# A change to a kernel

A Trainium2 kernel in raw Bass. Each change is traced through the code before it is run; then its result is given, and at the end why.

## The inputs

From the reference program:

~~~python
D_MODEL = 1024
BATCH = 1
SEQ = 256
DEPTH = 2
HEAD_DIM = 64
A_HEADS = D_MODEL // 256
B_HEADS = D_MODEL // 256
C_HEADS = D_MODEL // 128
A_WIDTH = A_HEADS * HEAD_DIM
B_WIDTH = B_HEADS * HEAD_DIM
C_WIDTH = C_HEADS * HEAD_DIM
D_MIX = A_WIDTH + B_WIDTH + C_WIDTH
CHUNK = 128
LN_EPS = 1e-5
RW_DECAY_LORA = 64
RW_A_LORA = 64
RW_GATE_LORA = 128
GN_EPS = 64e-5
C_KV_GROUPS = 2
C_Q_PER_GROUP = C_HEADS // C_KV_GROUPS
C_KV_WIDTH = C_KV_GROUPS * HEAD_DIM
CMP_BLOCK = 32
CMP_STRIDE = 16
CMP_HIDDEN = 2 * HEAD_DIM
SLC_BLOCK = 64
SLC_TOPK = 16
WINDOW = 512
Q_BLOCK = 128
NEG_INF = -1e30
FORCE = 1e4
ROPE_THETA = 500000.0
ROPE_DIM = HEAD_DIM // 4
D_FF = 2816
N_EXPERTS = 8
TOP_K = 2
PLE_DIM = 256
RMS_EPS = 1e-6
N_DENSE = (DEPTH + 1) // 2
N_MOE = DEPTH // 2
A_SIZES = (A_WIDTH, A_WIDTH)
B_SIZES = (B_WIDTH, B_WIDTH, B_WIDTH, RW_DECAY_LORA, RW_A_LORA, RW_GATE_LORA)
C_SIZES = (C_WIDTH,) + (C_KV_WIDTH,) * 6 + (3 * C_HEADS,)
A_COLS = 2 * A_WIDTH
N_MIXERS = 4
def setup_inputs(seed=0):
    out = dict(first_inputs(seed))
    for name, value in second_inputs(seed + 1).items():
        if name != "x":
            out[name + "_2"] = value
    return out
def setup_inputs(seed=0):
    import zlib
    import numpy as np
    out = dict(_drawn_inputs(seed))
    spreads = {}
    factors = {'router_b': 2.801,
     'ada_b_2': 3.617,
     'fox_fb_2': 28.376,
     'pool_scale_2': 3.31,
     'ret_gn_g_2': 3.85,
     'conv_b_2': 8.0,
     'conv_ln_g_2': 3.672,
     'conv_ln_b_2': 42.986}
    for name, (base, spread) in spreads.items():
        noise = np.random.default_rng([zlib.crc32(name.encode()), seed]).standard_normal(out[name].shape)
        drawn = base * np.exp(spread * noise) if base else spread * noise
        out[name] = __import__('jax').numpy.asarray(drawn.astype(out[name].dtype))
    for name, factor in factors.items():
        out[name] = (out[name] * factor).astype(out[name].dtype)
    return out
~~~

## The kernel

This version passes the check below. Parts that the changes do not touch are left out, as marked.

~~~python
import contextlib
import math
import numpy as np
import concourse.bass as bass
from concourse import mybir
from concourse.mybir import EngineType
F32 = mybir.dt.float32
I32 = mybir.dt.int32
ALU = mybir.AluOpType
ACT = mybir.ActivationFunctionType
AXX = mybir.AxisListType.X
WORKERS = (EngineType.PE, EngineType.Activation, EngineType.DVE)
P = 128
SEQ, D = 256, 1024
NT = SEQ // P
KD = D // P
HD = 64
FF = 2816
FB = FF // P
NE = 8
SLOT = 3072
ADA_TILES = 16
NSLOT = 11
NWALK = 4
COLS = SLOT // KD
DIN1, DIN2 = 2840, 2564
NEG = -1e30
# ... lines 28 to 33 stand in the diff
    def __init__(self, nc):
        self.nc, self.counting, self.sems, self.value = nc, True, {}, {}
    def sem(self, key):
        if key not in self.sems:
            self.sems[key] = self.nc.alloc_semaphore(key)
        return self.sems[key]
class Queue:
    def __init__(self, book, q, name, ordered):
        self.book, self.q, self.name, self.ordered = book, q, name, ordered
        self.again()
    def again(self):
        self.count, self.met, self.before, self.key = {}, {}, None, f"start_{self.name}"
        self.ins, self.unsignalled = None, False
    def part(self, stage):
        self.close()
        self.key = f"{stage}_{self.name}"
    def until(self, sem, value):
        if self.met.get(sem, 0) < value:
            self.met[sem] = value
            if not self.book.counting:
                self.q.wait_ge(self.book.sem(sem), value)
    def wait_ge(self, *signals):
        self.close()
        if not self.book.counting:
            for s in signals:
                self.until(*self.book.value[s])
# ... lines 60 to 69 left out
    def then_inc(self, signal):
        assert self.unsignalled
        self.unsignalled = False
        n = self.count[self.key] = self.count.get(self.key, 0) + 1
        if not self.book.counting:
            self.ins.then_inc(self.book.sem(self.key), 1)
            assert signal is None or self.book.value[signal] == (self.key, n), signal
        elif signal is not None:
            assert signal not in self.book.value, signal
            self.book.value[signal] = (self.key, n)
        self.before = (self.key, n)
    def load(self, dst, src, into, signal):
        self.close()
        key = f"landed_{into}"
        n = self.count[key] = self.count.get(key, 0) + 16
        if self.book.counting:
            self.book.value[signal] = (key, n)
        else:
            self.q.dma_start(dst, src).then_inc(self.book.sem(key), 16)
    def apart(self):
        self.close()
        self.met, self.before = {}, None
class Carve:
    def __init__(self, mem, at=0):
        self.mem, self.at, self.size = mem, at, mem.shape[1]
    def __call__(self, *dims):
        n = math.prod(dims)
        ap = self.mem[:, self.at:self.at + n]
        self.at += n
        assert self.at <= self.size, (self.at, self.size)
        if len(dims) == 2:
            ap = ap.rearrange("p (a b) -> p a b", a=dims[0])
        elif len(dims) == 3:
            ap = ap.rearrange("p (a b c) -> p a b c", a=dims[0], b=dims[1])
        elif len(dims) == 4:
            ap = ap.rearrange("p (a b c d) -> p a b c d", a=dims[0], b=dims[1], c=dims[2])
        return ap
def spread(ap, axis, n):
    ap = ap.unsqueeze(axis)
    shape = list(ap.shape)
    shape[axis] = n
    return ap.to_broadcast(shape)
def fields(table, at=0):
    out = {}
    for name, width in table:
# ... lines 115 to 117 left out
def const_arrays():
# ... lines 119 to 121 left out
    both, one, two = {}, {}, {}
    both["ident"] = (s == t)
    both["tri"] = (s <= t)
    diag = np.where(t <= s, 0.0, NEG)
    both["causal"] = np.concatenate([diag, np.zeros((P, P)), diag], 1)
# ... lines 127 to 132 stand in the diff
    one["tri64"] = (s <= t) & same
    one["shift"] = (t == s + 1)
    one["carry"] = (s == P - 1) & (t == 0)
# ... lines 136 to 158 left out
def const_places():
    both, one, two = const_arrays()
    places, shared = fields([(k, v.shape[1]) for k, v in both.items()])
# ... lines 162 to 172 left out
def build(nc, d):
    V, S, T, G = nc.vector, nc.scalar, nc.tensor, nc.gpsimd
    book = Book(nc)
    pe, dve, act = Queue(book, T, "pe", False), Queue(book, V, "dve", True), Queue(book, S, "act", True)
    sp, pool = Queue(book, nc.sync, "sp", False), Queue(book, G, "pool", False)
    queues = (pe, dve, act, sp, pool)
    def sb(name, n, dt=F32):
        return nc.alloc_sbuf_tensor(name, [P, n], dt)[:, :]
    places, shared_width, width1, width2 = const_places()
    h = sb("residual", NT * D).rearrange("p (i n) -> p i n", i=NT)
    xn_flat = sb("natural", NT * D)
    xn = xn_flat.rearrange("p (i n) -> p i n", i=NT)
    xt_flat = sb("transposed", KD * SEQ)
    xt = xt_flat.rearrange("p (k t) -> p k t", k=KD)
    zbuf = sb("z", NT * DIN1)
    cst = sb("constants", max(width1, width2))
# ... lines 189 to 191 left out
    gates_flat = sb("gates2", 2 * D)
    gates2 = gates_flat.rearrange("p (g n) -> p g n", g=2)
    cols = sb("layer_cols", 2 * 96).rearrange("p (l n) -> p l n", l=2)
# ... lines 195 to 201 stand in the diff
    cact, gains = mods[:, 112:112 + KD], mods[:, 96:112]
    z1 = zbuf[:, 0:NT * DIN1].rearrange("p (i n) -> p i n", i=NT)
# ... lines 204 to 211 left out
    def C(name):
        at, n = places[name]
        return cst[:, at:at + n]
    def stats(n):
        return stat[:, 64 + 48 * n:112 + 48 * n]
    def column(l, name):
        at, n = col_at[name]
        return cols[:, l, at:at + n]
    def slot(n):
        return ring[:, n, :]
# ... lines 222 to 228 left out
        at, n = small1[name]
        return slot(SMALL_SLOT)[:, at:at + n]
    def r1(name):
        at, n = rows1[name]
        return slot(ROWS_SLOT)[:, at:at + n]
    def s2(name):
        at, n = small2[name]
        return slot(SMALL2_SLOT)[:, at:at + n]
    def mm(out, stationary, moving, start=True, stop=True):
        return pe(T.matmul, out, stationary, moving, start=start, stop=stop)
    def turn(b, col, src):
        return pe(T.transpose, ps[:, b, col:col + P], src, C("ident"))
    def bank(b, **split):
        return ps[:, b, :].rearrange(f"p ({' '.join(split)} t) -> p {' '.join(split)} t", **split)
# ... lines 243 to 268 left out
            dve(V.tensor_scalar, diag[:, i, :], C("ident"), stat[:, i:i + 1], None, ALU.mult).then_inc(f"{s}.diag{i}")
# ... lines 270 to 351 left out
    def dve_add_residual(i, q, src):
        dve(V.tensor_tensor, h[:, i, q * 512:(q + 1) * 512], h[:, i, q * 512:(q + 1) * 512], src, ALU.add)
# ... lines 354 to 392 left out
        _, a, k, _ = rope_buffers(e)
# ... lines 394 to 398 left out
        _, _, k, _ = rope_buffers(e)
# ... lines 400 to 403 left out
        _, _, k, _ = rope_buffers(e)
# ... lines 405 to 540 left out
        for at in (ZC + 768, ZC + 1024):
# ... lines 542 to 558 left out
        act(S.copy, at_kT, bank(6, a=2)).then_inc(f"at.kT{l}")
# ... lines 560 to 577 left out
        src = bank(6 + i, a=4)
        lo = 1 if i == 0 else 0
# ... lines 580 to 663 left out
        act(S.copy, at_pct, bank(6, a=4)).then_inc(f"at.pct{l}")
# ... lines 665 to 688 left out
        n, per, _, _ = at_scores(ty, i)
# ... lines 690 to 699 left out
        n, per, _, s8g = at_scores(ty, i)
# ... lines 701 to 741 left out
        b, at = 2 + (2 * c + i) % 3, slice(512 * c, 512 * c + 512)
# ... lines 743 to 751 left out
        b, at = 2 + (2 * c + i) % 3, slice(512 * c, 512 * c + 512)
# ... lines 753 to 773 left out
        act(S.copy, rw_loT, bank(2, c=2)).then_inc(f"rw.loT{l}")
# ... lines 775 to 835 left out
        act(S.activation, rw_wn, cum, ACT.Exp, scale=-1.0)
# ... lines 837 to 848 left out
    RW_TURNS = [("kp", rw_kp, rw_pr[:, :, :, 0, :], 2), ("kq", rw_kq, rw_qT.rearrange("p a (i t) -> p a i t", i=NT), 3),
# ... lines 850 to 852 left out
        name, src, _, b = RW_TURNS[e]
# ... lines 854 to 866 left out
        name, _, dst, b = RW_TURNS[e]
        act.wait_ge(f"rw.turn{name}{l}")
        act(S.copy, dst, bank(b, a=2, i=NT)).then_inc(f"rw.{name}T{l}")
# ... lines 870 to 875 left out
        for n, src in enumerate((rw_qT, rw_hT)):
# ... lines 877 to 892 left out
        dve(V.tensor_tensor, rw_invT, spread(C("ident"), 1, 8), rw_lev, ALU.subtract).then_inc(f"rw.first{l}")
# ... lines 894 to 994 left out
        act(S.copy, rw_gT, bank(2, a=2)).then_inc(f"rw.gT{l}")
# ... lines 996 to 1086 left out
    fw = Carve(zbuf)
# ... lines 1088 to 1097 left out
        for half in range(2):
# ... lines 1099 to 1151 left out
        for part in range(2):
            act.load(ada_half[n % 2][part], d["ada"][ada][n][:, part * HALF_W:(part + 1) * HALF_W], f"ada{n % 2}", f"{s}.ada{n}")
    def dve_ada_sum(s, n):
        dve.part("ada")
        dve.wait_ge(f"{s}.ada{n}")
        if n:
            dve.wait_ge(f"{s}.up{n + 2}")
        for k in range(KD):
            row = ada_half[n % 2][k // 4].rearrange("p (k n) -> p k n", k=4)[:, k % 4, :]
# ... lines 1161 to 1177 left out
    def sp_ff(s, tiles, first, slot_free):
        for j in range(FB):
            if j < NSLOT:
                sp.wait_ge(*slot_free[j])
# ... lines 1182 to 1196 stand in the diff
        pe.then_inc("route.logits")
        pe.wait_ge("route.selected")
        mm(ps[:, 5, 0:NE], C("tri"), ro_sel[:, 0, :])
        mm(ps[:, 5, NE:2 * NE], C("tri"), ro_sel[:, 1, :], True, False)
        mm(ps[:, 5, NE:2 * NE], C("ones"), ro_sel[:, 0, :], False, True)
# ... lines 1202 to 1455 stand in the diff
        V.wait_ge(book.sem("all_added"), 4)
        V.memset(stat[:, 8:9], 0.0).then_inc(book.sem("moe_end_dve"), 1)
# ... lines 1458 to 1462 left out
    def pe_ple(l):
# ... lines 1464 to 1466 left out
        for n in range(6):
            c, i, at, width = ple_columns(n)
# ... lines 1469 to 1471 left out
            if c == 0:
                pe.wait_ge(f"{s}.xt{i}")
# ... lines 1474 to 1481 left out
            pe.then_inc(f"{s}.up{n}")
    def act_ple(l):
        s = f"ple{l}"
        act.part("ple")
        for n in range(6):
            _, i, _, width = ple_columns(n)
# ... lines 1488 to 1490 left out
            act(S.activation, pl_sg[:, i, 0:width], ps[:, 4 + n % 2, 0:width], ACT.Sigmoid).then_inc(f"{s}.sig{n}")
    def dve_ple(l):
        s = f"ple{l}"
        dve.part("ple")
        for n in range(6):
            _, i, at, width = ple_columns(n)
            dve.wait_ge(f"{s}.sig{n}", f"{s}.up{n}")
            dve(V.tensor_tensor, pl_sg[:, i, 0:width], pl_sg[:, i, 0:width], ps[:, 6 + n % 2, 0:width], ALU.mult).then_inc(f"{s}.mul{n}")
            dve(V.tensor_tensor, h[:, i, at:at + width], h[:, i, at:at + width], pl_sg[:, i, 0:width], ALU.add).then_inc(f"{s}.add{n}")
# ... lines 1500 to 1513 left out
        for e, (at, name) in enumerate(((8, "g_mix"), (32, "g_ffn"))):
# ... lines 1515 to 1520 left out
        for g, at in enumerate((16, 40)):
# ... lines 1522 to 1582 left out
        dve(V.tensor_copy, cf_y, bank(2, i=2)).then_inc(f"cf.y{l}")
# ... lines 1584 to 1611 left out
        src = bank(3 + which, a=2, i=NT)
# ... lines 1613 to 1625 left out
        act(S.activation, fx_e1, fx_e1, ACT.Exp, scale=-1.0).then_inc(f"fx.exp{l}")
# ... lines 1627 to 1667 left out
        n, _ = fx_scores(i)
# ... lines 1669 to 1724 left out
        act(S.copy, po_dT, bank(5, a=2)).then_inc(f"po.dT{l}")
# ... lines 1726 to 1751 left out
        at = 1540 + 256 * which
# ... lines 1753 to 1791 left out
        dve(V.tensor_copy, re_o, bank(6, i=2))
# ... lines 1793 to 1818 left out
    def dve_residual(s, after, which=None):
# ... lines 1820 to 2097 left out
    def slots_after_mixers1(l):
        done = (*outs1(l), "rope.ready1")
        return [(f"mix{l}.out11",), (f"mix{l}.used1",), (f"rw.out{l}",), (*outs1(l), f"at.blocks{l}")] + [done] * 7
# ... lines 2101 to 2216 left out
    def sp_mixers2(l, free):
# ... lines 2218 to 2222 left out
        sp.wait_ge(*free[SMALL2_SLOT])
# ... lines 2224 to 2226 left out
        for t in range(3):
            sp.wait_ge(*free[t])
# ... lines 2229 to 2237 left out
    def dve_final(s, parts, out, signal):
        dve.wait_ge(f"{s}.gain")
        for i in range(NT):
# ... lines 2241 to 2244 left out
            for q in range(2):
                at = slice(q * 512, (q + 1) * 512)
                dve(V.scalar_tensor_tensor, out=out[:, i, at], in0=h[:, i, at], scalar=stat[:, i:i + 1],
                    in1=slot(FINAL_SLOT)[:, at], op0=ALU.mult, op1=ALU.mult).then_inc(f"{signal}{i}{q}")
    def sp_final(s, n, free):
        sp.wait_ge(free)
        sp.load(slot(FINAL_SLOT)[:, 0:D], d["g_final"][n:n + 1].to_broadcast([P, D]), f"slot{FINAL_SLOT}", f"{s}.gain")
    def sp_program():
# ... lines 2253 to 2256 left out
        after = [(f"ffn0.down{NSLOT + n}",) for n in range(NSLOT - 1)] + [("ffn0.out11",)]
        sp_ple(0, after)
        sp_mixers1(1, [("ple0.up5",), ("ple0.gate1",), ("ple0.gate3",), ("ple0.gate5",)])
# ... lines 2260 to 2266 stand in the diff
        sp_ff("ffnb0", d["ffn2"], 0, slots_after_mixers2(0))
        after = [(f"ffnb0.down{NSLOT + n}",) for n in range(NSLOT - 1)] + [("ffnb0.out11",)]
        sp_mixers2(1, after)
# ... lines 2270 to 2275 left out
    def pe_first():
# ... lines 2277 to 2283 left out
        pe.wait_ge("route.most")
    def pe_second():
        pe.wait_ge("moe.done")
# ... lines 2287 to 2291 left out
    def act_first():
# ... lines 2293 to 2299 left out
        act.wait_ge("route.most")
    def act_second():
        act.wait_ge("moe.done")
# ... lines 2303 to 2309 left out
    def dve_first():
        dve(V.memset, stat[:, 13:14], 1.0).then_inc("one")
        dve_mixers1(0)
        dve.wait_ge("c.silu")
        dve_ff("ffn0", 0)
        dve_residual("ffn0", "ple0")
        dve_norm("ple0")
        dve_scale_xt("ple0", column(0, "g_ple"))
# ... lines 2318 to 2323 stand in the diff
        dve_norm("ple1")
        dve_scale_xt("ple1", column(1, "g_ple"))
        dve_ple(1)
# ... lines 2327 to 2337 left out
    def gathered():
# ... lines 2339 to 2348 left out
    for counting in (True, False):
        book.counting = counting
        for q in queues:
            q.again()
        first()
        apart()
        if counting:
            gathered()
        else:
            most = nc.values_load(most_i[0:1, 0:1], engines=WORKERS, min_val=0, max_val=SEQ)
            with nc.If(most <= P):
                gathered()
                apart()
            with nc.Else():
                everywhere()
# ... lines 2364 to 2366 left out
def column_tiles(w, cols=COLS):
    L, _, n = w.shape
# ... lines 2369 to 2374 left out
def row_tiles(w):
    L = w.shape[0]
    out = np.zeros((L, 3, P, 3, D), np.float32)
    blocks = w.reshape(L, KD, P, D)
# ... lines 2379 to 2381 left out
def ffn_tiles(w1, w3, w2):
    E = w1.shape[0]
    out = np.empty((E, FB, P, 3, D), np.float32)
    for e, w in enumerate((w1, w3)):
# ... lines 2386 to 2391 stand in the diff
    return np.concatenate([np.asarray(values[n], np.float32).reshape(2, P, w) for n, w in table], axis=2)
def pack_rows(table, values):
    return np.concatenate([values[n].reshape(2, w) for n, w in table], axis=1)
def lay_out(a):
    both, one, two = const_arrays()
# ... lines 2397 to 2399 left out
    gates = w_in[:, :, zc + 1280:].reshape(2, D, 2, 4, 3).transpose(0, 1, 4, 3, 2).reshape(2, D, 24)
# ... lines 2401 to 2433 left out
    return {
        "const1": np.concatenate(list(both.values()) + list(one.values()), 1), "const2": np.concatenate(list(two.values()), 1),
        "x": a["x"].reshape(NT, P, D).transpose(1, 0, 2),
        "pos": np.concatenate([tokens(a["positions"]), tokens(a["positions_2"])], 1),
# ... lines 2438 to 2444 stand in the diff
        "ffn2": ffn_tiles(a["ffn_w1_2"], a["ffn_w3_2"], a["ffn_w2_2"]),
    }
def kernel(**inputs):
# ... lines 2448 to 2461 left out
~~~

## The check

Each version is built for the chip and then run in the instruction-level simulator with its race detector on. The run must end, and the outputs must be finite and agree with the reference within bounds. A version can fail by a data race, a semaphore race, a deadlock, NaN or inf, wrong values, a read of memory that it has not written, or a refusal by the build. The simulator fills memory that was never written with NaN and refuses most reads of bytes that still belong to an earlier tile. The race detector takes semaphore waits and drains, with what follows from them, as order. Queue order serves between TensorE's matmuls and transposes, except in the row-tile case below; on another engine it does not order a compute instruction's write after an earlier compute instruction's read, whatever the distance. It also counts as data races, when nothing orders them, two engines on one PSUM bank and 32-partition quadrant, reads included; two matmuls from different row tiles of one tiling mode into one bank and quadrant; and two Pool instructions in which different Q7 cores both read or both write the same 16 partitions, the cores being counted from each operand's start partition. A wait on an engine's compute instruction covers its earlier compute instructions. Most reads of SBUF or PSUM bytes last written under another tensor's name are refused, padding included.

## Change 1, to the kernel above

~~~diff
--- before.py
+++ after.py
@@ -28,6 +28,7 @@
 NCMP = (SEQ - 32) // 16 + 1
 POOLW = (2, 4, 8, 16)
 CONVW = 31
+RANK_AT = (None, 5, 0, 6, 1, 2, 3, 4)
 TILES1 = -(-DIN1 // COLS)
 TILES2 = -(-DIN2 // COLS)
 class Book:
@@ -127,6 +128,8 @@
     both["ones"] = np.ones((P, P))
     both["before"] = np.broadcast_to((np.arange(8)[None, :] < np.arange(8)[:, None]).reshape(1, 64), (P, 64))
     both["slots"] = np.broadcast_to(np.arange(P)[None, :], (P, P))
+    both["ranks"] = np.broadcast_to(np.array(RANK_AT[1:])[None], (P, NE - 1))
+    both["room"] = np.broadcast_to(np.array([(0, 32, 32, 32, 32, 64, 64)[r] for r in RANK_AT[1:]])[None], (P, NE - 1))
     both["inv1"] = np.broadcast_to((1.0 / (f(500000.0) ** (np.arange(0, 16, 2, dtype=f) / f(16)))).astype(f)[None], (P, 8))
     both["inv2"] = np.broadcast_to((f(10000.0) ** (-np.arange(32, dtype=f) / f(32))).astype(f)[None], (P, 32))
     same = (s // 64 == t // 64)
@@ -195,7 +198,8 @@
     mods = sb("modulation", 2 * 48 + 16 + KD)
     posi = nc.alloc_sbuf_tensor("posi", [P, 2 * NT], I32)[:, :]
     most_i = nc.alloc_sbuf_tensor("most_tokens", [P, 1], I32)[:, :]
-    route_mem = sb("routing", 3 * NT * NE + 2 * NT * (NE + 1))
+    order_i = nc.alloc_sbuf_tensor("order", [P, NE], I32)[:, :]
+    route_mem = sb("routing", 5 * NT * NE)
     ring = nc.alloc_sbuf_tensor("ring", [P, NSLOT, SLOT], F32)[:, :, :]
     work = ring.rearrange("p s n -> p (s n)")[:, NWALK * SLOT:]
     ps = nc.alloc_psum_tensor("ps", [P, 8, 512], F32)[:, :, :]
@@ -1182,15 +1186,59 @@
             else:
                 sp.wait_ge(f"{s}.down{j - NSLOT}")
             sp.load(slot(j % NSLOT), tiles[first + j], f"slot{j % NSLOT}", f"{s}.block{j}")
+    NPIECE, RING_PIECES = FB // 2, 5
+    PIECE_HOME = [1, 2, 3, 4, 0]
+    CAP = [P if rank is None else (P, 96, 96, 96, 96, 64, 64)[rank] for rank in RANK_AT]
+    pieces = ring.rearrange("p s n -> p (s n)")[:, 0:RING_PIECES * 2 * SLOT].rearrange("p (s n) -> p s n", s=RING_PIECES)
+    def piece(n):
+        return pieces[:, PIECE_HOME[n % RING_PIECES], :]
+    def piece_up(n, half, k, block, blocks):
+        at = 2 * D * half + 2 * P * k + (block % 2) * P
+        return piece(n)[:, at:at + blocks * P]
+    def piece_down(n, block, q):
+        at = 4 * D + (block % 2) * D + q * 512
+        return piece(n)[:, at:at + 512]
+    def wave_jobs(cap):
+        if cap == P:
+            return [[(0, P, 0, 2 * p, 2)] for p in range(NPIECE)]
+        if cap == 64:
+            waves = [[(64 * g, 64, 0, 4 * w + 2 * g, 2) for g in range(2)] for w in range(NPIECE // 2)]
+            return waves + [[(64 * g, 64, 0, FB - 2 + g, 1) for g in range(2)]]
+        jobs = [[(t, 2 * p, 2) for p in range(4 * s, 4 * s + 4) for t in range(3)] for s in range(2)]
+        jobs.append([(t, b, 1) for b in range(16, FB) for t in range(3)])
+        return [[(32 * g, 32, 32 * t, b, n) for g, (t, b, n) in enumerate(part[w:w + 4])] for part in jobs for w in range(0, len(part), 4)]
+    WAVES, FIRST_WAVE = [], []
+    for e in range(NE):
+        FIRST_WAVE.append(len(WAVES))
+        WAVES += [(e, w, jobs) for w, jobs in enumerate(wave_jobs(CAP[e]))]
+    HOME, PIECE_WAVES = {}, [set() for _ in range(NE * NPIECE)]
+    for g, (e, _, jobs) in enumerate(WAVES):
+        for row, width, token, block, n in jobs:
+            PIECE_WAVES[e * NPIECE + block // 2].add(g)
+            for b in range(n):
+                HOME[e, token, block + b] = (g, b, row, width)
+    LAST_USE = [max(n for n in range(NE * NPIECE) if g in PIECE_WAVES[n]) for g in range(len(WAVES))]
+    def wave_shape(g):
+        jobs = WAVES[g][2]
+        return jobs[-1][0] + jobs[-1][1], jobs[0][4]
     lw = Carve(route_mem)
-    ro_L, ro_ex, ro_sel, ro_pos, ro_gate = lw(NT, NE), lw(NT, NE), lw(NT, NE), lw(NE + 1, NT), lw(NE + 1, NT)
-    ww = Carve(zbuf)
-    ro_gt, ro_eq = ww(NE, NE), ww(NE, NE)
+    ro_L, ro_ex, ro_sel = lw(NT, NE), lw(NT, NE), lw(NT, NE)
+    ro_pos, ro_gate = lw(NE, NT), lw(NE, NT)
+    mw = Carve(zbuf)
+    mo_hidT, mo_hid, mo_silu = mw(4, 2, P), mw(2, 2 * P), mw(2, 2 * P)
+    mo_pickg, mo_gT, mo_y, mo_pick = mw(NT, 3, P), mw(NT, 3, P), mw(3, 512), mw(NT, P)
+    mw = Carve(slot(NSLOT - 1))
+    mo_xg = mw(2, KD * P)
+    ro_pv, ro_gt, ro_eq = mw(NT, NE), mw(NE * NE), mw(NE * NE)
+    ro_cnt, ro_rank, ro_idx = mw(NE), mw(NE), mw(NE)
+    ro_one, ro_tmp = mw(NE - 1, NE - 1), mw(NE - 1, NE - 1)
     ro_sm = stat[:, 48:48 + NT]
+    def expert_tokens(e, k):
+        return mo_xg[:, e % 2, k * CAP[e]:(k + 1) * CAP[e]]
     def pe_route():
         pe.part("route")
         router = column(1, "router").rearrange("p (k e) -> p k e", k=KD)
-        pe.wait_ge("ffn1.xt1", "ffn1.natural")
+        pe.wait_ge("ffn1.xt1")
         for i in range(NT):
             for k in range(KD):
                 mm(ps[:, 4, NE * i:NE * i + NE], xt[:, k, i * P:(i + 1) * P], router[:, k, :], k == 0, k == KD - 1)
@@ -1202,254 +1250,345 @@
         mm(ps[:, 5, 2 * NE:3 * NE], C("ones"), ro_sel[:, 0, :], True, False)
         mm(ps[:, 5, 2 * NE:3 * NE], C("ones"), ro_sel[:, 1, :], False, True)
         pe.then_inc("route.counts")
+        pe_mo_gather(0)
+    def dve_beats(out, x, n):
+        other, own = spread(x, 1, n), spread(x, 2, n)
+        gt, eq = (a[:, 0:n * n].rearrange("p (e j) -> p e j", e=n) for a in (ro_gt, ro_eq))
+        dve(V.tensor_tensor, gt, other, own, ALU.is_gt)
+        dve(V.tensor_tensor, eq, other, own, ALU.is_equal)
+        dve(V.tensor_tensor, eq, eq, C("before").rearrange("p (e j) -> p e j", e=NE)[:, 0:n, 0:n], ALU.mult)
+        dve(V.tensor_tensor, gt, gt, eq, ALU.add)
+        dve(V.tensor_reduce, out, gt, AXX, ALU.add)
     def dve_route():
         dve.part("route")
         dve.wait_ge("route.logits")
         dve(V.tensor_tensor, ro_L, ps[:, 4, 0:NT * NE].rearrange("p (i e) -> p i e", i=NT), spread(column(1, "rb"), 1, NT), ALU.add)
         for i in range(NT):
-            other, own = spread(ro_L[:, i, :], 1, NE), spread(ro_L[:, i, :], 2, NE)
-            dve(V.tensor_tensor, ro_gt, other, own, ALU.is_gt)
-            dve(V.tensor_tensor, ro_eq, other, own, ALU.is_equal)
-            dve(V.tensor_tensor, ro_eq, ro_eq, C("before").rearrange("p (e j) -> p e j", e=NE), ALU.mult)
-            dve(V.tensor_tensor, ro_gt, ro_gt, ro_eq, ALU.add)
-            dve(V.tensor_reduce, ro_sel[:, i, :], ro_gt, AXX, ALU.add)
+            dve_beats(ro_sel[:, i, :], ro_L[:, i, :], NE)
         dve(V.tensor_scalar, ro_sel, ro_sel, 1.5, None, ALU.is_lt).then_inc("route.selected")
         dve(V.tensor_reduce, ro_sm, ro_L, AXX, ALU.max)
         dve(V.tensor_tensor, ro_ex, ro_L, spread(ro_sm, 2, NE), ALU.subtract).then_inc("route.shifted")
+        dve.wait_ge("route.counts")
+        dve(V.tensor_tensor, ro_pv, ps[:, 5, 0:2 * NE].rearrange("p (i e) -> p i e", i=NT), ro_sel, ALU.mult)
+        dve(V.tensor_scalar, ro_pv, ro_pv, -1.0, None, ALU.add)
+        dve(V.tensor_copy, ro_cnt, ps[:, 5, 2 * NE:3 * NE])
+        dve(V.tensor_copy, ro_pos[:, 0, :], ro_pv[:, :, 0])
+        dve_mo_select(0)
+    def dve_order():
+        n = NE - 1
+        dve.part("route")
+        dve_beats(ro_rank[:, 0:n], ro_cnt[:, 1:NE], n)
+        dve(V.tensor_tensor, ro_one, spread(ro_rank[:, 0:n], 1, n), spread(C("ranks"), 2, n), ALU.is_equal)
+        dve(V.tensor_tensor, ro_tmp, ro_one, spread(C("slots")[:, 1:NE], 1, n), ALU.mult)
+        dve(V.tensor_reduce, ro_idx[:, 0:n], ro_tmp, AXX, ALU.add)
+        dve(V.tensor_scalar, ro_idx[:, 0:n], ro_idx[:, 0:n], float(NPIECE), None, ALU.mult)
+        dve(V.tensor_copy, order_i[:, 0:n], ro_idx[:, 0:n])
+        dve(V.tensor_tensor, ro_tmp, ro_one, spread(ro_cnt[:, 1:NE], 1, n), ALU.mult)
+        dve(V.tensor_reduce, ro_idx[:, 0:n], ro_tmp, AXX, ALU.add)
+        dve(V.tensor_tensor, ro_cnt[:, 1:NE], ro_idx[:, 0:n], C("room"), ALU.add)
+        dve(V.tensor_reduce, ro_sm[:, 0:1], ro_cnt, AXX, ALU.max)
+        dve(V.tensor_copy, most_i, ro_sm[:, 0:1]).then_inc("route.most")
+        for i in range(NT):
+            dve(V.tensor_tensor, ro_tmp, ro_one, spread(ro_pv[:, i, 1:NE], 1, n), ALU.mult)
+            dve(V.tensor_reduce, ro_pos[:, 1:NE, i], ro_tmp, AXX, ALU.add)
+        dve_mo_xg(0)
+        dve.part("route")
         dve.wait_ge("route.exp")
         dve(V.tensor_tensor, ro_ex, ro_ex, ro_sel, ALU.mult)
         dve(V.tensor_reduce, ro_sm, ro_ex, AXX, ALU.add)
         dve(V.reciprocal, ro_sm, ro_sm)
         dve(V.tensor_tensor, ro_ex, ro_ex, spread(ro_sm, 2, NE), ALU.mult)
-        dve(V.memset, ro_pos, -1.0)
-        dve(V.memset, ro_gate, 0.0)
-        dve(V.tensor_copy, ro_gate.rearrange("p e i -> p i e")[:, :, 0:NE], ro_ex)
-        pv = ro_pos.rearrange("p e i -> p i e")[:, :, 0:NE]
-        dve.wait_ge("route.counts")
-        dve(V.tensor_tensor, pv, ps[:, 5, 0:2 * NE].rearrange("p (i e) -> p i e", i=NT), ro_sel, ALU.mult)
-        dve(V.tensor_scalar, pv, pv, -1.0, None, ALU.add)
-        dve(V.tensor_reduce, ro_sm[:, 0:1], ps[:, 5, 2 * NE:3 * NE], AXX, ALU.max)
-        dve(V.tensor_copy, most_i, ro_sm[:, 0:1]).then_inc("route.most")
+        dve(V.tensor_copy, ro_gate[:, 0, :], ro_ex[:, :, 0])
+        for i in range(NT):
+            dve(V.tensor_tensor, ro_tmp, ro_one, spread(ro_ex[:, i, 1:NE], 1, n), ALU.mult)
+            dve(V.tensor_reduce, ro_gate[:, 1:NE, i], ro_tmp, AXX, ALU.add)
+        dve.then_inc("route.gates")
     def act_route():
         act.part("route")
         act.wait_ge("route.shifted")
         act(S.activation, ro_ex, ro_ex, ACT.Exp).then_inc("route.exp")
     def sp_moe():
-        for n in range(NE * FB):
-            if n < NSLOT:
-                sp.wait_ge(*slots_after_mixers1(1)[n])
-            else:
-                sp.until("moe_freed", n + 1 - NSLOT)
-            sp.load(slot(n % NSLOT), d["moe"][n], f"slot{n % NSLOT}", f"moe.block{n}")
-    fw = Carve(zbuf)
-    mo_xg, mo_y = fw(KD, P), fw(D)
-    mo_pick, mo_pickg, mo_gT, mo_silu, mo_hid = fw(NT, P), fw(NT, P), fw(NT, P), fw(2, P), fw(2, P)
+        free = slots_after_mixers1(1)
+        order = [None] * NE
+        for n in range(NE * NPIECE):
+            e, p = divmod(n, NPIECE)
+            if n < RING_PIECES:
+                sp.wait_ge(*free[2 * PIECE_HOME[n]], *free[2 * PIECE_HOME[n] + 1])
+            if n == NPIECE:
+                sp.wait_ge("route.most")
+                if not book.counting:
+                    for r in range(1, NE):
+                        order[r] = nc.values_load(order_i[0:1, r - 1:r], engines=(EngineType.SP,), min_val=0, max_val=NPIECE * (NE - 1))
+            if n >= RING_PIECES:
+                sp.until("moe_freed", n + 1 - RING_PIECES)
+            src = d["moe"][n] if e == 0 or book.counting else d["moe"][order[e] + p]
+            sp.load(piece(n), src, f"piece{n % RING_PIECES}", f"moe.piece{n}")
     def dve_mo_select(e):
         dve.part("mo")
         if e:
             dve.wait_ge(f"mo.gathered{e - 1}")
         for i in range(NT):
-            dve(V.tensor_scalar, mo_pick[:, i, :], C("slots"), ro_pos[:, e, i:i + 1], None, ALU.is_equal)
+            dve(V.tensor_scalar, mo_pick[:, i, 0:CAP[e]], C("slots")[:, 0:CAP[e]], ro_pos[:, e, i:i + 1], None, ALU.is_equal)
         dve.then_inc(f"mo.pick{e}")
+    def pe_mo_gather(e):
+        pe.part("mo")
+        pe.wait_ge(f"mo.pick{e}")
+        if e == 0:
+            pe.wait_ge("ffn1.natural")
+        if e > 1:
+            pe.wait_ge(f"mo.gT{e - 2}1")
+        for k in range(KD):
+            for i in range(NT):
+                mm(ps[:, 6 + k // 4, (k % 4) * CAP[e]:(k % 4 + 1) * CAP[e]], xn[:, i, k * P:(k + 1) * P], mo_pick[:, i, 0:CAP[e]],
+                   i == 0, i == NT - 1)
+        pe.then_inc(f"mo.gathered{e}")
+    def dve_mo_xg(e):
+        dve.part("mo")
+        n = CAP[e]
+        dve.wait_ge(f"mo.gathered{e}")
+        for q in range(2):
+            dve(V.tensor_tensor, mo_xg[:, e % 2, 4 * q * n:(4 * q + 4) * n].rearrange("p (k t) -> p k t", k=4),
+                ps[:, 6 + q, 0:4 * n].rearrange("p (k t) -> p k t", k=4), spread(column(1, "g_ffn")[:, 4 * q:4 * q + 4], 2, n), ALU.mult)
+        dve.then_inc(f"mo.xg{e}")
+    def row_places(e, i):
+        if CAP[e] == 96:
+            return mo_pickg[:, i].rearrange("p b t -> p (b t)").rearrange("p (a t) -> p a t", a=4), spread(C("slots")[:, 0:96], 1, 4)
+        if CAP[e] == 64:
+            return mo_pickg[:, i, 0, :].rearrange("p (a t) -> p a t", a=2), spread(C("slots")[:, 0:64], 1, 2)
+        return mo_pickg[:, i, 0, :], C("slots")
     def dve_mo_weights(e):
         dve.part("mo")
         if e:
-            dve.wait_ge(f"mo.pickturn{e - 1}")
-        for i in range(NT):
-            dve(V.tensor_scalar, mo_pickg[:, i, :], C("slots"), ro_pos[:, e, i:i + 1], ro_gate[:, e, i:i + 1], ALU.is_equal, ALU.mult)
+            dve.wait_ge(f"mo.pickturn{e - 1}1")
+        for i in range(NT):
+            out, places = row_places(e, i)
+            dve(V.tensor_scalar, out, places, ro_pos[:, e, i:i + 1], ro_gate[:, e, i:i + 1], ALU.is_equal, ALU.mult)
         dve.then_inc(f"mo.pickg{e}")
-    def pe_mo_gather(e):
+    def pe_mo_pick_turn(e, i):
         pe.part("mo")
-        pe.wait_ge(f"mo.pick{e}")
+        pe.wait_ge(f"mo.pickg{e}", f"mo.added{e - 1}1" if e else "mo.xg1")
+        for b in range(3 if CAP[e] == 96 else 1):
+            turn(6 + i, b * P, mo_pickg[:, i, b, :])
+        pe.then_inc(f"mo.pickturn{e}{i}")
+    def act_mo_pick_turn(e, i):
+        act.part("mo")
+        n = 3 if CAP[e] == 96 else 1
+        act.wait_ge(f"mo.pickturn{e}{i}")
         if e:
-            pe.wait_ge(f"mo.xg{e - 1}")
-        for k in range(KD):
-            for i in range(NT):
-                mm(ps[:, 4 + k // 4, (k % 4) * P:(k % 4 + 1) * P], xn[:, i, k * P:(k + 1) * P], mo_pick[:, i, :], i == 0, i == NT - 1)
-        pe.then_inc(f"mo.gathered{e}")
-    def dve_mo_xg(e):
-        dve.part("mo")
-        dve.wait_ge(f"mo.gathered{e}")
-        for q in range(2):
-            dve(V.tensor_tensor, mo_xg[:, 4 * q:4 * q + 4, :], bank(4 + q, k=4),
-                spread(column(1, "g_ffn")[:, 4 * q:4 * q + 4], 2, P), ALU.mult)
-        dve.then_inc(f"mo.xg{e}")
-    def pe_mo_up(n):
-        e, j = divmod(n, FB)
-        w = slot(n % NSLOT)
+            act.wait_ge(f"mo.scattered{e - 1}1")
+        act(S.copy, mo_gT[:, i, 0:n, :], ps[:, 6 + i, 0:n * P].rearrange("p (b t) -> p b t", b=n)).then_inc(f"mo.gT{e}{i}")
+    def pe_mo_up(g):
+        e, w, jobs = WAVES[g]
         pe.part("mo")
-        pe.wait_ge(f"moe.block{n}")
-        if j == 0:
+        for _, _, _, block, _ in jobs:
+            pe.wait_ge(f"moe.piece{e * NPIECE + block // 2}")
+        if w == 0:
             pe.wait_ge(f"mo.xg{e}")
-        if j > 1:
-            pe.wait_ge(f"mo.hid{n - 2}")
-        elif e:
-            pe.wait_ge(f"mo.added{e - 1}")
+        if g > 1:
+            pe.wait_ge(f"mo.hid{g - 2}")
         for half in range(2):
             for k in range(KD):
-                mm(ps[:, j % 2, half * P:(half + 1) * P], w[:, half * D + k * P:half * D + (k + 1) * P], mo_xg[:, k, :], k == 0, k == KD - 1)
-        pe.then_inc(f"mo.up{n}")
-    def act_mo_silu(n):
-        e, j = divmod(n, FB)
+                for row, width, token, block, n in jobs:
+                    mm(ps[row:row + width, g % 2, half * 2 * P:half * 2 * P + n * P], expert_tokens(e, k)[:, token:token + width],
+                       piece_up(e * NPIECE + block // 2, half, k, block, n), k == 0, k == KD - 1)
+        pe.then_inc(f"mo.up{g}")
+    def act_mo_silu(g):
+        rows, n = wave_shape(g)
         act.part("mo")
-        act.wait_ge(f"mo.up{n}")
-        if n > 1:
-            act.wait_ge(f"mo.hid{n - 2}")
-        act(S.activation, mo_silu[:, j % 2, :], ps[:, j % 2, 0:P], ACT.Silu).then_inc(f"mo.silu{n}")
-    def dve_mo_hid(n):
-        e, j = divmod(n, FB)
+        act.wait_ge(f"mo.up{g}")
+        if g > 1:
+            act.wait_ge(f"mo.hid{g - 2}")
+        act(S.activation, mo_silu[0:rows, g % 2, 0:n * P], ps[0:rows, g % 2, 0:n * P], ACT.Silu).then_inc(f"mo.silu{g}")
+    def dve_mo_hid(g):
+        rows, n = wave_shape(g)
         dve.part("mo")
-        dve.wait_ge(f"mo.silu{n}")
-        if n > 1:
-            dve.until("moe_freed", n - 1)
-        dve(V.tensor_tensor, mo_hid[:, j % 2, :], mo_silu[:, j % 2, :], ps[:, j % 2, P:2 * P], ALU.mult).then_inc(f"mo.hid{n}")
+        dve.wait_ge(f"mo.silu{g}")
+        if g > 1:
+            dve.wait_ge(f"mo.turned{g - 2}")
+        dve(V.tensor_tensor, mo_hid[0:rows, g % 2, 0:n * P], mo_silu[0:rows, g % 2, 0:n * P], ps[0:rows, g % 2, 2 * P:2 * P + n * P],
+            ALU.mult).then_inc(f"mo.hid{g}")
+    def pe_mo_turn(g):
+        rows, n = wave_shape(g)
+        pe.part("mo")
+        pe.wait_ge(f"mo.hid{g}")
+        if g:
+            pe.wait_ge(f"mo.hidT{g - 1}")
+        for b in range(n):
+            pe(T.transpose, ps[:, 5, b * P:b * P + rows], mo_hid[0:rows, g % 2, b * P:(b + 1) * P], C("ident")[0:rows, 0:rows])
+        pe.then_inc(f"mo.turned{g}")
+    def act_mo_turn(g):
+        rows, n = wave_shape(g)
+        act.part("mo")
+        act.wait_ge(f"mo.turned{g}")
+        if g > 3:
+            act.wait_ge(f"mo.down{LAST_USE[g - 4]}")
+        act(S.copy, mo_hidT[:, g % 4, 0:n, 0:rows], ps[:, 5, 0:n * P].rearrange("p (b t) -> p b t", b=n)[:, :, 0:rows]).then_inc(f"mo.hidT{g}")
+    def turned_block(e, token, block):
+        g, b, row, width = HOME[e, token, block]
+        return mo_hidT[:, g % 4, b, row:row + width]
     def pe_mo_down(n):
-        e, j = divmod(n, FB)
-        w = slot(n % NSLOT)
+        e, p = divmod(n, NPIECE)
         pe.part("mo")
-        pe.wait_ge(f"mo.hid{n}")
-        if j == 0 and e:
+        pe.wait_ge(f"mo.hidT{max(PIECE_WAVES[n])}")
+        if p == 0 and e:
             pe.wait_ge(f"mo.y{e - 1}")
-        for q in range(2):
-            mm(ps[:, 2 + q, :], mo_hid[:, j % 2, :], w[:, 2 * D + q * 512:2 * D + (q + 1) * 512], j == 0, j == FB - 1)
+        if CAP[e] == 96:
+            for a in range(12):
+                block, row = 2 * p + (a // 3) % 2, 32 * (a % 4)
+                mm(ps[row:row + 32, 2 + a // 4, :], turned_block(e, 32 * (a % 3), block), piece_down(n, block, a // 6),
+                   p == 0, p == NPIECE - 1)
+        else:
+            for block in (2 * p, 2 * p + 1):
+                for q in range(2):
+                    out = ps[:, 2 + q, :] if CAP[e] == P else ps[64 * q:64 * q + 64, 2, :]
+                    mm(out, turned_block(e, 0, block), piece_down(n, block, q), block == 0, block == FB - 1)
         pe.key = "moe_freed"
         pe.then_inc(f"mo.down{n}")
     def act_mo_y(e):
         act.part("mo")
-        act.wait_ge(f"mo.down{e * FB + FB - 1}")
+        act.wait_ge(f"mo.down{(e + 1) * NPIECE - 1}")
         if e:
-            act.wait_ge(f"mo.scattered{e - 1}")
+            act.wait_ge(f"mo.scattered{e - 1}1")
+        for b in range({P: 2, 96: 3, 64: 1}[CAP[e]]):
+            act(S.copy, mo_y[:, b, :], ps[:, 2 + b, :])
+        act.then_inc(f"mo.y{e}")
+    def pe_mo_scatter(e, i):
+        pe.part("mo")
+        pe.wait_ge(f"mo.y{e}", f"mo.gT{e}{i}")
+        if i:
+            pe.wait_ge(f"mo.added{e}0")
+        elif e + 2 < NE:
+            pe.wait_ge(f"mo.xg{e + 2}")
+        else:
+            pe.wait_ge(f"mo.gT{min(e + 1, NE - 1)}1")
         for q in range(2):
-            act(S.copy, mo_y[:, q * 512:(q + 1) * 512], ps[:, 2 + q, :])
-        act.then_inc(f"mo.y{e}")
-    def pe_mo_pick_turn(e):
-        pe.part("mo")
-        pe.wait_ge(f"mo.pickg{e}")
-        if e:
-            pe.wait_ge(f"mo.added{e - 1}")
-        for i in range(NT):
-            turn(6, i * P, mo_pickg[:, i, :])
-        pe.then_inc(f"mo.pickturn{e}")
-    def act_mo_pick_turn(e):
-        act.part("mo")
-        act.wait_ge(f"mo.pickturn{e}")
-        act(S.copy, mo_gT, ps[:, 6, 0:2 * P].rearrange("p (i t) -> p i t", i=NT)).then_inc(f"mo.gT{e}")
-    SCATTER_BANKS = (0, 1, 6, 7)
-    def pe_mo_scatter(e):
-        pe.part("mo")
-        pe.wait_ge(f"mo.y{e}", f"mo.gT{e}", f"mo.hid{e * FB + FB - 1}")
-        for n, b in enumerate(SCATTER_BANKS):
-            mm(ps[:, b, :], mo_gT[:, n // 2, :], mo_y[:, (n % 2) * 512:(n % 2 + 1) * 512])
-        pe.then_inc(f"mo.scattered{e}")
-    def dve_mo_add(e):
+            if CAP[e] == P:
+                rows = [(q, 0, P)]
+            elif CAP[e] == 96:
+                rows = [(0, 0, P), (1, 0, 64)] if q == 0 else [(1, 64, P), (2, 0, P)]
+            else:
+                rows = [(0, 64 * q, 64 * q + 64)]
+            for n, (b, lo, hi) in enumerate(rows):
+                mm(ps[:, 6 + q, :], mo_gT[lo:hi, i, 0 if CAP[e] == P else b, :], mo_y[lo:hi, b, :], n == 0, n == len(rows) - 1)
+        pe.then_inc(f"mo.scattered{e}{i}")
+    def dve_mo_add(e, i):
         dve.part("mo")
-        dve.wait_ge(f"mo.scattered{e}")
-        for n, b in enumerate(SCATTER_BANKS):
-            dve_add_residual(n // 2, n % 2, ps[:, b, :])
-        dve.then_inc(f"mo.added{e}")
+        dve.wait_ge(f"mo.scattered{e}{i}")
+        for q in range(2):
+            dve_add_residual(i, q, ps[:, 6 + q, :])
+        dve.then_inc(f"mo.added{e}{i}")
     def pe_gathered():
-        pe_mo_gather(0)
-        for e in range(NE):
-            pe_mo_up(e * FB)
-            for j in range(FB):
-                if j + 1 < FB:
-                    pe_mo_up(e * FB + j + 1)
-                pe_mo_down(e * FB + j)
-                if j == 1:
-                    pe_mo_pick_turn(e)
-            if e + 1 < NE:
-                pe_mo_gather(e + 1)
-            pe_mo_scatter(e)
+        for g in range(len(WAVES) + 2):
+            if g < len(WAVES):
+                pe_mo_up(g)
+            if 0 < g <= len(WAVES):
+                pe_mo_turn(g - 1)
+            for n in range(NE * NPIECE):
+                if max(PIECE_WAVES[n]) == g - 2:
+                    pe_mo_down(n)
+            if g < len(WAVES):
+                e, w, _ = WAVES[g]
+                if w == 1 and e + 1 < NE:
+                    pe_mo_gather(e + 1)
+                if w in (3, 4) and e:
+                    pe_mo_scatter(e - 1, w - 3)
+                if w == 5:
+                    pe_mo_pick_turn(e, 0)
+                    pe_mo_pick_turn(e, 1)
+        for i in range(NT):
+            pe_mo_scatter(NE - 1, i)
     def act_gathered():
-        for e in range(NE):
-            for j in range(FB):
-                act_mo_silu(e * FB + j)
-                if j == 2:
-                    act_mo_pick_turn(e)
-            act_mo_y(e)
+        for g in range(len(WAVES) + 1):
+            if g < len(WAVES):
+                act_mo_silu(g)
+            if g:
+                act_mo_turn(g - 1)
+            if g < len(WAVES):
+                e, w, _ = WAVES[g]
+                if w == 1 and e:
+                    act_mo_y(e - 1)
+                if w == 5:
+                    act_mo_pick_turn(e, 0)
+                    act_mo_pick_turn(e, 1)
+        act_mo_y(NE - 1)
     def dve_gathered():
-        dve_mo_select(0)
-        dve_mo_xg(0)
-        for e in range(NE):
-            dve_mo_weights(e)
-            for j in range(FB):
-                dve_mo_hid(e * FB + j)
-                if j == 2 and e + 1 < NE:
-                    dve_mo_select(e + 1)
-            if e + 1 < NE:
+        for g in range(len(WAVES)):
+            e, w, _ = WAVES[g]
+            dve_mo_hid(g)
+            if w == 0 and e + 1 < NE:
+                dve_mo_select(e + 1)
+            if w == 1 and e + 1 < NE:
                 dve_mo_xg(e + 1)
-            dve_mo_add(e)
+            if w == 2:
+                dve_mo_weights(e)
+            if w in (3, 4) and e:
+                dve_mo_add(e - 1, w - 3)
+        for i in range(NT):
+            dve_mo_add(NE - 1, i)
         dve.part("moe_end")
         dve(V.memset, stat[:, 8:9], 0.0).then_inc("moe.done")
     aw = Carve(zbuf)
-    al_gate, al_silu, al_hid, al_zero = aw(NE, SEQ), aw(2, SEQ), aw(2, SEQ), aw(P)
+    al_gate, al_silu, al_hid = aw(NE, SEQ), aw(2, SEQ), aw(2, SEQ)
     al_rep = xn_flat.rearrange("p (i e t) -> p i e t", i=NT, e=NE)
     def pe_spread_gates():
-        T.wait_ge(book.sem("all_rep"), 3)
+        T.wait_ge(book.sem("all_rep"), 2)
         for n in range(4):
             i, e0 = divmod(n, 2)
             for e in range(4):
                 t = T.matmul(ps[:, n, e * P:(e + 1) * P], al_rep[:, i, 4 * e0 + e, :], C("ident"), start=True, stop=True)
             t.then_inc(book.sem("all_spread"), 1)
-        for b in range(4, 8):
-            T.matmul(ps[:, b, :], al_zero, cst[:, 0:512], start=True, stop=False)
         T.wait_ge(book.sem("all_gate"), 4)
     def dve_spread_gates():
-        V.memset(al_zero, 0.0).then_inc(book.sem("all_rep"), 1)
-        for i in range(NT):
-            V.tensor_copy(al_rep[:, i], spread(ro_ex[:, i, :], 2, P)).then_inc(book.sem("all_rep"), 1)
+        V.wait_ge(book.sem(book.value["route.gates"][0]), book.value["route.gates"][1])
+        for i in range(NT):
+            V.tensor_copy(al_rep[:, i], spread(ro_gate[:, :, i], 2, P)).then_inc(book.sem("all_rep"), 1)
         for n in range(4):
             i, e0 = divmod(n, 2)
             V.wait_ge(book.sem("all_spread"), n + 1)
             V.tensor_copy(al_gate[:, 4 * e0:4 * e0 + 4, i * P:(i + 1) * P], bank(n, e=4)).then_inc(book.sem("all_gate"), 1)
         V.wait_ge(book.sem("all_gate"), 4)
-    def pe_all_up(turn, j):
-        w = slot(j)
-        landed, n = book.value[f"moe.block{j}"]
-        T.wait_ge(book.sem(landed), turn * 16 + n)
-        if j > 1:
-            T.wait_ge(book.sem("all_hid"), turn * NSLOT + j - 1)
+    def pe_all_up(n):
+        landed, value = book.value[f"moe.piece{n // 2}"]
+        T.wait_ge(book.sem(landed), value)
+        if n > 1:
+            T.wait_ge(book.sem("all_hid"), n - 1)
         for half in range(2):
             for k in range(KD):
-                t = T.matmul(ps[:, 2 * half + j % 2, 0:SEQ], w[:, half * D + k * P:half * D + (k + 1) * P], xt[:, k, :],
-                             start=k == 0, stop=k == KD - 1)
+                t = T.matmul(ps[:, 2 * half + n % 2, 0:SEQ], piece_up(n // 2, half, k, n, 1), xt[:, k, :], start=k == 0, stop=k == KD - 1)
         t.then_inc(book.sem("all_up"), 1)
-    def pe_all_down(turn, j):
-        w = slot(j)
-        T.wait_ge(book.sem("all_hid"), turn * NSLOT + j + 1)
+    def pe_all_down(n):
+        T.wait_ge(book.sem("all_hid"), n + 1)
         for i in range(NT):
             for q in range(2):
-                t = T.matmul(ps[:, 4 + 2 * i + q, :], al_hid[:, j % 2, i * P:(i + 1) * P],
-                             w[:, 2 * D + q * 512:2 * D + (q + 1) * 512], start=False, stop=False)
-        t.then_inc(book.sem("moe_freed"), 1)
-    def act_all_silu(turn, j):
-        S.wait_ge(book.sem("all_up"), turn * NSLOT + j + 1)
-        if j > 1:
-            S.wait_ge(book.sem("all_hid"), turn * NSLOT + j - 1)
-        S.activation(al_silu[:, j % 2, :], ps[:, j % 2, 0:SEQ], ACT.Silu).then_inc(book.sem("all_silu"), 1)
-    def dve_all_hid(turn, e, j):
-        V.wait_ge(book.sem("all_silu"), turn * NSLOT + j + 1)
-        V.tensor_tensor(al_silu[:, j % 2, :], al_silu[:, j % 2, :], al_gate[:, e, :], ALU.mult).then_inc(book.sem("all_weighted"), 1)
-        V.wait_ge(book.sem("all_weighted"), turn * NSLOT + j + 1)
-        if j > 1:
-            V.wait_ge(book.sem("moe_freed"), turn * NSLOT + j - 1)
-        V.tensor_tensor(al_hid[:, j % 2, :], al_silu[:, j % 2, :], ps[:, 2 + j % 2, 0:SEQ], ALU.mult).then_inc(book.sem("all_hid"), 1)
+                t = T.matmul(ps[:, 4 + 2 * i + q, :], al_hid[:, n % 2, i * P:(i + 1) * P], piece_down(n // 2, n, q),
+                             start=n == 0, stop=n == NE * FB - 1)
+        if n % 2:
+            t.then_inc(book.sem("moe_freed"), 1)
+        else:
+            t.then_inc(book.sem("all_down"), 1)
+    def act_all_silu(n):
+        S.wait_ge(book.sem("all_up"), n + 1)
+        if n > 1:
+            S.wait_ge(book.sem("all_hid"), n - 1)
+        S.activation(al_silu[:, n % 2, :], ps[:, n % 2, 0:SEQ], ACT.Silu).then_inc(book.sem("all_silu"), 1)
+    def dve_all_hid(n):
+        V.wait_ge(book.sem("all_silu"), n + 1)
+        V.tensor_tensor(al_silu[:, n % 2, :], al_silu[:, n % 2, :], al_gate[:, n // FB, :], ALU.mult).then_inc(book.sem("all_weighted"), 1)
+        V.wait_ge(book.sem("all_weighted"), n + 1)
+        if n > 1:
+            V.wait_ge(book.sem(("all_down", "moe_freed")[n % 2]), n // 2)
+        V.tensor_tensor(al_hid[:, n % 2, :], al_silu[:, n % 2, :], ps[:, 2 + n % 2, 0:SEQ], ALU.mult).then_inc(book.sem("all_hid"), 1)
     def everywhere():
         pe_spread_gates()
         dve_spread_gates()
-        with nc.Fori(0, NE, engines=WORKERS) as e, nc.Fori(0, FB // NSLOT, engines=WORKERS) as c:
-            turn = e * (FB // NSLOT) + c
-            pe_all_up(turn, 0)
-            for j in range(NSLOT):
-                if j + 1 < NSLOT:
-                    pe_all_up(turn, j + 1)
-                pe_all_down(turn, j)
-                act_all_silu(turn, j)
-                dve_all_hid(turn, e, j)
-        for b in range(4, 8):
-            t = T.matmul(ps[:, b, :], al_zero, cst[:, 0:512], start=False, stop=True)
-        t.then_inc(book.sem("all_end"), 1)
-        V.wait_ge(book.sem("all_end"), 1)
+        pe_all_up(0)
+        for n in range(NE * FB):
+            if n + 1 < NE * FB:
+                pe_all_up(n + 1)
+            pe_all_down(n)
+            act_all_silu(n)
+            dve_all_hid(n)
+        V.wait_ge(book.sem("moe_freed"), NE * NPIECE)
         for n in range(4):
             at = h[:, n // 2, (n % 2) * 512:(n % 2 + 1) * 512]
             V.tensor_tensor(at, at, ps[:, 4 + n, :], ALU.add).then_inc(book.sem("all_added"), 1)
@@ -2260,7 +2399,10 @@
         sp.wait_ge(*outs1(1))
         sp.load(cst[:, shared_width:width2], d["const2"], "const", "const2")
         sp_moe()
-        after = [(f"mo.down{NE * FB - NSLOT + n}",) for n in range(NSLOT)]
+        after = [(f"mo.down{NE * NPIECE - 1}",)] * NSLOT
+        for n in range(NE * NPIECE - RING_PIECES, NE * NPIECE):
+            at = 2 * PIECE_HOME[n % RING_PIECES]
+            after[at:at + 2] = [(f"mo.down{n}",)] * 2
         sp_ple(1, after)
         sp_final("final1", 0, after[FINAL_SLOT][0])
         sp_mixers2(0, [("ple1.up5",), ("ple1.gate1",), ("ple1.gate3",), ("ple1.gate5",)])
@@ -2318,6 +2460,7 @@
         dve_ple(0)
         dve_mixers1(1)
         dve_route()
+        dve_order()
         dve.wait_ge("route.most")
     def dve_second():
         dve.wait_ge("moe.done")
@@ -2386,6 +2529,11 @@
         out[:, :, :, e] = w.reshape(E, KD, P, FB, P).transpose(0, 3, 2, 1, 4).reshape(E, FB, P, D)
     out[:, :, :, 2] = w2.reshape(E, FB, P, D)
     return out.reshape(E * FB, P, 3 * D)
+def expert_pieces(w1, w3, w2):
+    E, n = w1.shape[0], FB // 2
+    up = [w.reshape(E, KD, P, n, 2 * P).transpose(0, 3, 2, 1, 4).reshape(E, n, P, 2 * D) for w in (w1, w3)]
+    down = w2.reshape(E, n, 2, P, D).transpose(0, 1, 3, 2, 4).reshape(E, n, P, 2 * D)
+    return np.concatenate(up + [down], axis=3).reshape(E * n, P, 6 * D)
 def by_partition(v):
     return v.reshape(v.shape[0], -1, P).transpose(0, 2, 1)
 def pack(table, values):
@@ -2438,7 +2586,7 @@
         "small1": small1, "rows1": rows1, "rows1b": rows1b, "w_in": column_tiles(w_in), "w_out": row_tiles(w_out),
         "kc_w1": cmp_w1(a["nsa_kc_w1"]), "vc_w1": cmp_w1(a["nsa_vc_w1"]), "ple_proj": ple,
         "ple_gate": column_tiles(a["ple_gate_w"]), "ffn": ffn_tiles(a["ffn_w1"], a["ffn_w3"], a["ffn_w2"]),
-        "moe": ffn_tiles(a["moe_w1"][0], a["moe_w3"][0], a["moe_w2"][0]),
+        "moe": expert_pieces(a["moe_w1"][0], a["moe_w3"][0], a["moe_w2"][0]),
         "g_final": np.concatenate([a["g_final"], a["final_g_2"]]).reshape(2, D),
         "small2": small2, "rows2": rows2, "cols": cols.transpose(1, 0, 2), "c": c[0], "ada": column_tiles(a["ada_w_2"]),
         "w_in2": column_tiles(w_in2), "w_out2": row_tiles(a["w_out_2"]),
~~~

### Trace

1. The hunks in order.
 - `RANK_AT` is new. Constants `ranks` and `room` join `both`, 7 columns each.
 - `order_i` is new in SBUF, and `routing` becomes 5*2*8 = 80 columns.
 - The expert ring becomes 5 pieces of 2 slots (`RING_PIECES`, `PIECE_HOME`). `CAP` sets capacities, and `wave_jobs`, `HOME`, `PIECE_WAVES`, `LAST_USE` are tables. `mo_*` buffers are carved anew in `zbuf` and slot 10.
 - Routing adds a rank sort (`dve_beats`, `dve_order`). Gather of expert 0 moves ahead of the branch.
 - `sp_moe` loads by piece and waits on `moe_freed`.
 - The gathered path runs by waves: up in banks 0 and 1, down in banks 2 to 4, turns in bank 5, gather, scatter and pick turns in banks 6 and 7.
 - `everywhere` is unrolled over 176 blocks.
 - The `after` table, `dve_order` call, `expert_pieces` and `"moe"` input layout change.

2. Space. The first `mw` takes 1024 + 512 + 512 + 768 + 768 + 1536 + 256 = 5376 of `zbuf`'s 2*2840 = 5680. In slot 10: 2048 + 16 + 64 + 64 + 24 + 49 + 49 = 2314 of 3072. Both assertions in `Carve` hold. Five pieces cover 5*6144 = 30720 columns, slots 0 to 9, so slot 10 is disjoint from them.

3. Capacities. `RANK_AT` is (None, 5, 0, 6, 1, 2, 3, 4), so `CAP` is 128, 64, 128, 64, 96, 96, 96, 96. Wave counts: 128 gives 11 waves; 64 gives 5 + 1 = 6; 96 gives 3 + 3 + 5 = 11. Every expert therefore has waves 0 to 5, so scheduled actions at w = 1, 3, 4 and 5 all occur.

4. Does `mo_pickg` get fully written before `turn` reads it? For 96, four groups of 96 fill 384 = 3*128. For 64, two groups of 64 fill one block of 128. For 128 the block is written whole. `turn` reads 3, 1 and 1 blocks respectively, so no unwritten bytes are read.

5. PSUM in a wave: jobs at rows 32g or 64g give separate column tiles with full K, and half 1 opens in the same bank after half 0 has finished all its k. The Trainium skill's page on PSUM says `first_mm` clears bits but not data, so half 0's finished values survive. For 96, the twelve down outputs sit on distinct quadrants of banks 2 to 4, and each has its own open group. For 64, q picks partitions 0-63 or 64-127 of bank 2. No group loses its bits.

6. Turned buffers: `mo_hidT[:, g % 4]` is rewritten after `mo.down{LAST_USE[g - 4]}`. For 96, piece 1 spans waves 0 and 1, so `LAST_USE[0]` is piece 1 within the expert, whose down is issued two iterations after wave 1. The turn of wave 4 is issued in iteration 5, later than iteration 3. That wait can be met.

7. Expert 0 and the ring. Wave g needs only piece g. Down of piece n is issued in iteration n + 2, by `max(PIECE_WAVES[n]) == g - 2`. In iteration g, `pe_mo_up(g)` needs piece g, whose load needs `sp.until("moe_freed", n + 1 - RING_PIECES)`, that is down g-5, issued in iteration g-3. Live pieces at an up are g-2, g-1 and g, three of five. It runs.

8. Does the same hold for a 96 expert? Wave 3 needs pieces 4 and 5; piece 5 needs down 0, whose last wave is 0, issued in iteration 2. Wave 4 needs piece 6, hence down 1, last wave 1, issued in iteration 3. Wave 5 needs piece 7, hence down 2, last wave 2, issued in iteration 4. Wave 7 needs piece 9, hence down 4, last wave 3, issued in iteration 5. All precede the up that needs them.

9. And for a 64 expert? `(64 * g, 64, 0, 4 * w + 2 * g, 2)` gives wave w blocks 4w and 4w+2, so pieces 2w and 2w+1: two new pieces a wave. Expert 1 has base piece 11 and waves 11 to 16.
 - g = 11: pieces 11 and 12, needing downs 6 and 7, issued in iterations 8 and 9. Met.
 - g = 12: pieces 13 and 14, needing downs 8 and 9, issued in iterations 10 and 11. Met.
 - g = 13: pieces 15 and 16. Piece 15 needs down 10, last wave 10, issued in iteration 12. Piece 16 needs `moe_freed` at 16 + 1 - 5 = 12, which is down 11, counting from down 0 as value 1.

10. When is down 11 issued? `PIECE_WAVES[11]` is {11}, so it belongs to iteration g = 13. In that iteration the body first calls `pe_mo_up(g)`, then `pe_mo_turn(g - 1)`, and only then loops over downs. `pe_mo_up(13)` starts with `pe.wait_ge(f"moe.piece{...}")` for 15 and 16. The PE queue thus waits for piece 16, SP holds piece 16 until down 11, and down 11 stands behind that wait on PE.

11. Could another increment raise `moe_freed` to 12? Only `pe.key = "moe_freed"` followed by `then_inc` in `pe_mo_down` does so on this path, once per piece; the next helper's `pe.part("mo")` resets the key. Downs 0 to 10 give 11. Could the wait be dropped by `met`? `until` skips only when a value at least as great was already awaited, and the values here rise by one. Six pieces (11 to 16) must be held, and the ring has five. The cycle is closed.

12. Does the gathered branch run? `most` is the largest of the counts plus `room` (0, 32, 32, 32, 32, 64, 64 by rank). 256 tokens with two experts each average 64 per expert, and ranks 5 and 6 are the smallest of the seven sorted experts, so the limits are plausible for the draw. If a limit is exceeded, `everywhere` runs instead: it consumes pieces in order, increments `moe_freed` on each odd block, and holds at most about two pieces, so it does not hang. The actual counts are not printed.

13. Other places, briefly. `order_i` is written before `route.most`, and SP loads it after `sp.wait_ge("route.most")`, before piece 11. `everywhere` waits for `route.gates` before reading `ro_gate`, and its `al_rep` write over `xn` follows `mo.gathered0`, which `dve_mo_xg(0)` awaited on that engine. Scatter slices of 64 rows go to one bank together only with 128-row matmuls, not with another 64-row tile.

14. Weighing: the printed lines show no race or unwritten read ahead of iteration 13, and on the gathered path the PE-SP cycle there holds on every schedule. The remaining doubt is which branch the data takes. The forecast is a hang at the first 64-token expert's third wave.

Verdict before the run: it deadlocks (chance of passing: 6 in 100).

### Result

The version deadlocked.

~~~text
DeadlockException: Deadlock detected!
simulate(): machine quiescent with 39 timeline(s) still parked — deadlock:
  Core 0: PE waits for SP, SP waits for PE.
  The program has branches, so an instruction said to be still to come may never run.
  Core 0: PE is stuck at I-6257 (Matmult, kernel.py:68): landed_piece1 (Sem126) is 48 and must be >= 64. SP I-293 (DMACopy, kernel.py:89) would add 16, but comes 1 instruction after I-21286, where SP is stuck; 14 more instructions would add to it.
  Core 0: SP is stuck at I-21286 (FusedRegOps, just before kernel.py:89): moe_freed (Sem130) is 11 and must be >= 12. PE I-6297 (Matmult, 
~~~

## Trying a fix

Step 10 holds: `landed_piece1` 48 of 64 is piece 16; SP's `moe_freed` 11 of 12 is down 11. Downs must precede the up. Likewise `pe_mo_scatter(6, 0)`, at expert 7's wave 3, awaits `mo.gT71`, made at wave 5; banks 6 and 7 need only `mo.gT61`.

~~~diff
--- before.py
+++ after.py
@@ -1461,5 +1461,5 @@
             pe.wait_ge(f"mo.xg{e + 2}")
         else:
-            pe.wait_ge(f"mo.gT{min(e + 1, NE - 1)}1")
+            pe.wait_ge(f"mo.gT{e}1")
         for q in range(2):
             if CAP[e] == P:
@@ -1480,11 +1480,11 @@
     def pe_gathered():
         for g in range(len(WAVES) + 2):
+            for n in range(NE * NPIECE):
+                if max(PIECE_WAVES[n]) == g - 2:
+                    pe_mo_down(n)
             if g < len(WAVES):
                 pe_mo_up(g)
             if 0 < g <= len(WAVES):
                 pe_mo_turn(g - 1)
-            for n in range(NE * NPIECE):
-                if max(PIECE_WAVES[n]) == g - 2:
-                    pe_mo_down(n)
             if g < len(WAVES):
                 e, w, _ = WAVES[g]
~~~

Iteration 13 now issues downs 11 and 12 before `pe_mo_up(13)`, so pieces 15 and 16 can land. Each down waits for `mo.hidT` of wave g-2, whose turn PE issued one iteration earlier, and `mo.y` of the previous expert also comes from an earlier iteration. The last scatters wait only for copies already queued. Bank, buffer and piece waits keep their order. The doubt is a value or race fault in waves that the hang hid. Chance of passing: 87 in 100.

The patched version passed the check.

The pass confirms that the reordered downs and `mo.gT{e}1` complete together; no run tested either alone, and the patched version was not run on a chip. The patch cures both cycles. It adds an order: an up now stands behind the downs of its iteration, where there are any, and so behind their waits for `mo.hidT`. "wait only for copies" is false: the i = 1 scatter also waits for `mo.added{e}0`, an addition. `max_val=SEQ` needs mending too: rank 1 can reach 256 + 32.

## Why change 1 failed

The rule comes from the code: a queue cannot pass its own wait, so whatever frees a piece has to stand in PE's queue ahead of the wait for the load that it admits. Before the change each up needed one block, one step ahead of its down, in a ring of eleven.

The same rule governs the scatter: it may await the copy that last read its banks, not one fed by a later PE turn. Before, the scatter awaited its own expert's `mo.gT{e}`, turned earlier.

A chip, not run, would hang as well, since each wait is on a semaphore count that nothing else on this path supplies. The Trainium skill's page on debugging hangs names an unsatisfiable set of semaphore waits as a cause.

The trace in hindsight. The forecast was right, by the real cause. Steps 9 to 11 decided it, and they hold.

Step 12 rested partly on a guess about the draw, since the token counts are not printed. The result settles it: a stop at these two values belongs to the gathered branch, because `everywhere` takes pieces in order and needs no six at once. The run of the failing version says nothing about its later waves. The trace missed the second cycle there, at expert 7's w = 3, which the patched version removes with `mo.gT{e}1`; its pass shows the later waves complete.

To carry over. When a ring of weights is resized and its consumer order is reshaped into waves, count for each wave shape the pieces still unfreed when its loads are awaited, taking release at its place in the consumer's queue, and compare that with the ring length. Then check, for each expert at which a wait takes its other form, that it names a signal whose producer does not stand behind the wait. Here that was expert 6, the last but one, where `min(e + 1, NE - 1)` is 7 and clamps nothing.
